# A change to a kernel

A Trainium2 kernel in Tile. Each change is traced through the code before it is run; then its result is given, and at the end why.

## The inputs

From the reference program:

~~~python
D_MODEL = 1024
BATCH = 1
SEQ = 128
DEPTH = 2
DEC_BATCH = 1
DEC_SEQ = 512
PAST_LEN = 128
GRID_W = 64
N_MIXERS = 2
N_MLA = (DEPTH + 1) // 2
N_FOURIER = DEPTH // 2
N_HEADS = 8
QK_NOPE = 128
QK_ROPE = 64
V_DIM = 128
Q_LORA = 512
KV_LORA = 256
AXIS_FREQS = QK_ROPE // 4
ROPE_THETA = 10000.0
N_FGROUPS = 4
FGROUP_DIM = D_MODEL // N_FGROUPS
D_FF = 2816
N_MOD = 9
Q_BLOCK = 128
EPS = 1e-6
ATTN_SCALE = 1.0 / math.sqrt(QK_NOPE + QK_ROPE)
kernel_name = "mla_fnet_macaron_dit_step"
_drawn_inputs = setup_inputs
def setup_inputs(seed: int = 0) -> dict:
    key = jax.random.key(seed)
    ks = jax.random.split(key, 24)
    f32 = jnp.float32
    D = D_MODEL
    nrm = lambda k, shape, s: (jax.random.normal(k, shape, f32) * s)
    return {
        "x_prompt": nrm(ks[0], (BATCH, SEQ, D), 1.0),
        "x_sample": nrm(ks[1], (DEC_BATCH, DEC_SEQ, D), 1.0),
        "cache_ckv": nrm(ks[2], (DEC_BATCH, N_MLA, PAST_LEN, KV_LORA), 1.0),
        "cache_kpe": nrm(ks[3], (DEC_BATCH, N_MLA, PAST_LEN, QK_ROPE), 1.0),
        "c": nrm(ks[4], (DEC_BATCH, D), 1.0),
        "c_ctx": nrm(ks[5], (D,), 1.0),
        "w_mod": nrm(ks[6], (DEPTH, D, N_MOD * D), 0.5 * D ** -0.5),
        "b_mod": nrm(ks[7], (DEPTH, N_MOD * D), 0.01),
        "norm_g": 1.0 + nrm(ks[8], (DEPTH, 3, D), 0.05),
        "ffn_wg": nrm(ks[9], (DEPTH, 2, D, D_FF), D ** -0.5),
        "ffn_wu": nrm(ks[10], (DEPTH, 2, D, D_FF), D ** -0.5),
        "ffn_wd": nrm(ks[11], (DEPTH, 2, D_FF, D), D_FF ** -0.5),
        "mla_w_dq": nrm(ks[12], (N_MLA, D, Q_LORA), D ** -0.5),
        "mla_q_norm": 1.0 + nrm(ks[13], (N_MLA, Q_LORA), 0.05),
        "mla_w_uq": nrm(ks[14], (N_MLA, Q_LORA, N_HEADS * (QK_NOPE + QK_ROPE)), Q_LORA ** -0.5),
        "mla_w_dkv": nrm(ks[15], (N_MLA, D, KV_LORA + QK_ROPE), D ** -0.5),
        "mla_kv_norm": 1.0 + nrm(ks[16], (N_MLA, KV_LORA), 0.05),
        "mla_w_ukv": nrm(ks[17], (N_MLA, KV_LORA, N_HEADS * (QK_NOPE + V_DIM)), KV_LORA ** -0.5),
        "mla_w_o": nrm(ks[18], (N_MLA, N_HEADS * V_DIM, D), (N_HEADS * V_DIM) ** -0.5),
        "fourier_w": nrm(ks[19], (N_FOURIER, D, D), D ** -0.5),
        "fourier_b": nrm(ks[20], (N_FOURIER, D), 0.01),
        "final_norm": 1.0 + nrm(ks[21], (D,), 0.05),
    }
def setup_inputs(seed=0):
    import zlib
    import numpy as np
    out = dict(_drawn_inputs(seed))
    spreads = {}
    factors = {'cache_ckv': 6.644, 'cache_kpe': 8.0, 'b_mod': 3.95, 'mla_q_norm': 8.0, 'fourier_b': 8.0}
    for name, (base, spread) in spreads.items():
        noise = np.random.default_rng([zlib.crc32(name.encode()), seed]).standard_normal(out[name].shape)
        drawn = base * np.exp(spread * noise) if base else spread * noise
        out[name] = __import__('jax').numpy.asarray(drawn.astype(out[name].dtype))
    for name, factor in factors.items():
        out[name] = (out[name] * factor).astype(out[name].dtype)
    return out
~~~

## The kernel

This version passes the check below. Parts that the changes do not touch are left out, as marked.

~~~python
import math
from contextlib import ExitStack
import numpy as np
import concourse.bass as bass
import concourse.tile as tile
from concourse import mybir
from concourse.masks import make_identity
from concourse._compat import with_exitstack
F32 = mybir.dt.float32
F32R = mybir.dt.float32r
I32 = mybir.dt.int32
AF = mybir.ActivationFunctionType
ALU = mybir.AluOpType
AX = mybir.AxisListType
P = 128
D = 1024
KT = D // P
NS = 512
NP = 128
NT = NS + NP
NA = 384
NB = NT - NA
NX = NA + 2
NY = NB + 2
# ... lines 25 to 29 left out
SCALE = 1.0 / math.sqrt(192.0)
UNIT = 2048
RAW = 1024
CHUNKS = (4, 4, 2, 4, 4, 4)
MAGIC = float(0x5F3759DF)
SWAP = [(i + 16) % 32 for i in range(32)]
C_BMOD = 0
C_NG = C_BMOD + 2 * NMOD * KT
C_FN = C_NG + 2 * 3 * KT
C_QN = C_FN + KT
C_KN = C_QN + 4
# ... lines 41 to 47 stand in the diff
    def feed(self, d, H):
        k = self.k
        x = k.xs(d, H)
        if d < KT - 1:
            self.acc[H] = k.add_square(self.acc[H], x, H)
        else:
            self.acc[H] = [self.acc[H], k.add_square(None, x, H)]
        t = k.half(H, F32)
        k.nc.scalar.activation(t, x, AF.Copy, scale=k.cst[:, C_FN + d : C_FN + d + 1])
        self.xg[H].append(t)
    def finish(self, H):
        self.task[H] = self.k.spawn(self.k.final(self.xg[H], self.acc[H], H))
class Units:
    def __init__(self, k):
# ... lines 62 to 74 stand in the diff
        raws = []
        for c in range(0, cols, RAW):
            e = min(RAW, cols - c)
            raw = self.k.raw()
            nc.sync.dma_start(raw[:, :e], ap[:, c : c + e])
# ... lines 80 to 85 stand in the diff
                eng.tensor_tensor(
                    lo[:, c + o : c + o + w],
                    raw[:, o : o + w],
                    hi[:, c + o : c + o + w].bitcast(F32),
                    op=ALU.subtract,
                )
        return hi, lo
    def get(self):
        if not self.ready:
            self.prefetch()
        return self.ready.pop(0).join()
# ... lines 97 to 110 left out
class Norm:
# ... lines 112 to 122 left out
    def feed(self, d, H):
        k = self.k
        if not self.started:
            self.started = True
            k.need_mod((self.l, 3 * self.i), (self.l, 3 * self.i + 1))
        self.scale(d, H)
        if H == self.carrier:
            self.extend(d)
        self.square(d, H)
    def scale(self, d, H):
        k, nc = self.k, self.k.nc
        sc = k.mod[self.l][3 * self.i + 1]
        x = k.xs(d, H)
        hi, lo = (k.tah(), k.tah()) if H == 0 else (k.tbh(), k.tbh())
        for cols, c in k.parts(H):
            s = sc[:, d, c : c + 1]
            nc.scalar.activation(hi[:, cols], x[:, cols], AF.Copy, scale=s)
            k.mark = nc.vector.scalar_tensor_tensor(
                lo[:, cols], x[:, cols], s, hi[:, cols].bitcast(F32), ALU.mult, ALU.subtract
            )
        self.h[H][d] = (hi, lo)
    def extend(self, d):
        nc = self.k.nc
        sh = self.k.mod[self.l][3 * self.i][:, d, :]
        cols = slice(NA, NX) if self.carrier == 0 else slice(NB, NY)
        hi, lo = self.h[self.carrier][d]
        nc.scalar.copy(hi[:, cols], sh)
        nc.gpsimd.tensor_tensor(lo[:, cols], sh, hi[:, cols].bitcast(F32), op=ALU.subtract)
    def square(self, d, H):
        self.acc[H] = self.k.add_square(self.acc[H], self.k.xs(d, H), H, self.adder)
    def finish(self, H):
        self.task[H] = self.k.spawn(self.k.rstd(self.acc[H], H, D, not self.columns, *self.pauses[H]))
    def later(self, H, pace=500):
        self.feeds[H] = self.k.spawn(self.feed_all(H, pace))
    def feed_all(self, H, pace):
        for d in range(KT):
            yield pace
            self.feed(d, H)
        self.finish(H)
    def get(self, H):
        if self.feeds[H] is not None:
            self.feeds[H].join()
        return self.h[H]
    def r(self, H):
        self.get(H)
        return self.task[H].join()
class Kern:
    def __init__(self, tc, ctx, io):
        self.tc = tc
        self.nc = tc.nc
        self.io = io
# ... lines 174 to 177 left out
        self.cpool = ent(tc.tile_pool(name="cst", bufs=1))
        self.apool = ent(tc.tile_pool(name="apool", bufs=40))
        self.bpool = ent(tc.tile_pool(name="bpool", bufs=46))
        self.ppool = ent(tc.tile_pool(name="ppool", bufs=3))
        self.rpool = ent(tc.tile_pool(name="rpool", bufs=3))
        self.wpool = ent(tc.tile_pool(name="wpool", bufs=3))
        self.spool = ent(tc.tile_pool(name="spool", bufs=4))
# ... lines 185 to 190 left out
    def name(self, s):
        self.n += 1
        return f"{s}_{self.n}"
    def raw(self):
        return self.rpool.tile([P, RAW], F32, tag="raw", name=self.name("raw"))
    def ta(self, dt=F32R):
        return self.tah(dt)[:, :NA]
    def tah(self, dt=F32R):
        return self.apool.tile([P, NX], dt, tag="a", name=self.name("a"))
    def tb(self, dt=F32R):
        return self.tbh(dt)[:, :NB]
    def tbh(self, dt=F32R):
        return self.bpool.tile([P, NY], dt, tag="b", name=self.name("b"))
    def half(self, H, dt=F32R):
        return self.ta(dt) if H == 0 else self.tb(dt)
    def small(self, w, dt=F32):
        return self.spool.tile([P, w], dt, tag=f"sm{w}", name=self.name("sm"))
    def bank(self):
        return self.ps1.tile([P, 512], F32, tag="t", name=self.name("t"))
    def bank2(self):
        return self.ps2.tile([P, 1024], F32, tag="s", name=self.name("s"))
    def const(self, shape, name, dt=F32):
        return self.cpool.tile(shape, dt, tag=name, name=name)
    def open_phase(self, name):
        self.phase = self.tc.tile_pool(name=self.name(name), bufs=1)
        return self.phase.__enter__()
# ... lines 217 to 223 left out
    def tick(self, ns):
        self.now += ns
        for t in list(self.tasks):
            while not t.done and t.wake <= self.now:
                t.step()
            if t.done and t in self.tasks:
                self.tasks.remove(t)
    def mm3(self, out, terms, n, first=True, last=True):
        mm = self.nc.tensor.matmul
        end = len(terms) - 1
        for i, ((wh, wl), (xh, xl)) in enumerate(terms):
            mm(out, wh, xh, start=first and i == 0, stop=False)
            mm(out, wh, xl, start=False, stop=False)
            mm(out, wl, xh, start=False, stop=last and i == end)
            if i < end:
                self.tick(3 * n / 2.35)
        self.last = 3 * n / 2.35
    def split(self, src, hi, lo, eng=None):
        self.nc.scalar.copy(hi, src)
        i = (eng or self.nc.vector).tensor_tensor(lo, src, hi.bitcast(F32), op=ALU.subtract)
        if eng is None:
            self.mark = i
        else:
            self.pmark = i
    def add_square(self, acc, src, H, eng=None):
        sq = self.half(H, F32)
        self.nc.scalar.activation(sq, src, AF.Square)
        if acc is None:
            return sq
        i = (eng or self.nc.gpsimd).tensor_tensor(acc, acc, sq, op=ALU.add)
        if eng is None:
            self.pmark = i
        return acc
    def rstd(self, acc, H, dim, bcast=True, lag=6000, gap=4200, copy=True):
        nc = self.nc
        n = NA if H == 0 else NB
        nb = n // P
        accs = acc if isinstance(acc, list) else [acc]
        yield lag
        st = self.bank()
        for j in range(nb):
            for i, a in enumerate(accs):
                nc.tensor.matmul(
                    st[:, j : j + 1],
# ... lines 268 to 273 left out
        nc.vector.tensor_scalar(v, st[:, :nb], 1.0 / dim, EPS, ALU.mult, ALU.add)
        y = self.spool.tile([P, 4], F32, tag="rstd", name=self.name("rstd"), bufs=6)[:, :nb]
# ... lines 276 to 278 left out
        yield max(0, gap - 1500)
        dgs = []
        for j in range(nb):
            dg = self.spool.tile([P, P], F32, tag="dg", name=self.name("dg"), bufs=3)
            nc.vector.tensor_scalar(dg, self.ident, y[:, j : j + 1], None, ALU.mult)
            dgs.append(dg)
        yield min(gap, 1500)
        ps = self.bank()
        for j in range(nb):
            nc.tensor.matmul(ps[:, j * P : (j + 1) * P], self.ones, dgs[j], start=True, stop=True)
        if not copy:
            return ps[:, :n]
        r = self.half(H, F32)
        nc.scalar.copy(r, ps[:, :n])
        return r
    def xs(self, d, H):
        return self.x[d][:, 0:NA] if H == 0 else self.x[d][:, NA:NT]
    def parts(self, H):
        return [(slice(0, NA), 0)] if H == 0 else [(slice(0, P), 0), (slice(P, NB), 1)]
    def mod_finish(self, l, m, ds=slice(0, KT)):
        nc = self.nc
        t = self.mod[l][m]
        o = C_BMOD + (l * NMOD + m) * KT
        b = self.cst[:, o + ds.start : o + ds.stop]
        for c in range(2):
            nc.vector.tensor_tensor(t[:, ds, c], t[:, ds, c], b, op=ALU.add)
            if m % 3 == 1:
                o = C_NG + (l * 3 + m // 3) * KT
                g = self.cst[:, o + ds.start : o + ds.stop]
# ... lines 308 to 317 stand in the diff
            if not self.modpre:
                self.modidle = self.modstop
                if self.modstop:
                    yield 0
                    continue
                self.mod_load()
            (l, m, d), raw = self.modpre.pop(0)
            self.mod_load()
            for c in range(2):
                yield paces[l, m]
                with self.tc.issue_after(self.mark.ins):
                    nc.vector.tensor_tensor_reduce(
                        self.junk,
                        raw,
                        self.crow[:, c * D : (c + 1) * D],
                        1.0,
                        0.0,
                        ALU.mult,
                        ALU.add,
                        self.mod[l][m][:, d, c : c + 1],
                    )
            if d == KT - 1:
                self.mod_finish(l, m)
                self.mod_ready.add((l, m))
    def mod_load(self):
# ... lines 343 to 345 left out
        raw = self.wmt[self.modn % 2]
        self.modn += 1
        self.nc.sync.dma_start(raw, self.io["wm"][l, m * KT + d])
        self.modpre.append(((l, m, d), raw))
# ... lines 350 to 362 left out
        if all(lm in self.mod_ready for lm in lms):
# ... lines 364 to 370 left out
    def keep_warm(self, n):
        ps = self.bank()
        for i in range(n):
            self.nc.tensor.matmul(ps[:, :P], self.ones, self.ones, start=True, stop=True)
    def mod_steps(self, m, d0, nd, tiles, pace):
        nc = self.nc
        w = nd * P // 4
        nb = w // P
        ps = self.bank()
        k = 0
        for t, nk in tiles:
            yield pace
            for i in range(nk):
                for j in range(4):
                    o = i * nd * P + j * w
# ... lines 386 to 393 left out
        row = self.ppool.tile([P, NT], F32, tag="p", name=self.name("row"))
        nc.scalar.copy(row[:, :w], ps[:, :w])
        tr = self.bank()
        for b in range(nb):
            nc.tensor.transpose(tr[:, b * P : (b + 1) * P], row[:, b * P : (b + 1) * P], self.ident)
        for b in range(nb):
            nc.vector.tensor_copy(
                self.mod[0][m][:, d0 + b : d0 + nd : nb, :],
                tr[:, b * P : (b + 1) * P].rearrange("p (j x) -> p j x", x=32)[:, :, 0:2],
            )
        self.mod_finish(0, m, slice(d0, d0 + nd))
    def add_x(self, ps, d, H, gate, nxt=None):
        for cols, c in self.parts(H):
            xd = self.xs(d, H)[:, cols]
            self.mark = self.nc.vector.scalar_tensor_tensor(
                xd, ps[:, cols], gate[:, d, c : c + 1], xd, ALU.mult, ALU.add
            )
        if nxt is not None:
            nxt.feed(d, H)
# ... lines 413 to 428 left out
    def scaled(self, ps, nrm, H):
# ... lines 430 to 432 left out
        bias = None
        if H == nrm.carrier:
            bias = self.spool.tile([P, 2, 2], F32, tag="gub", name=self.name("gub"), bufs=6)
# ... lines 436 to 445 left out
        for cols, c in self.parts(H):
# ... lines 447 to 450 left out
        hi, lo = self.half(H), self.half(H)
        self.split(g, hi, lo)
        return hi, lo
    def gate_up(self, w, nrm, H):
        ps = self.bank2()
        self.products(ps, w, nrm, H, [(k, m) for k in range(KT) for m in range(2)])
        gu, bias = self.scaled(ps, nrm, H)
        return gu, bias
    def gate_up_all(self, ws, nrm, gA, gB, free):
        c = nrm.carrier
        first = []
        for w in ws:
            gu, bias = self.gate_up(w, nrm, 0)
# ... lines 464 to 468 left out
    def gate_up_rest(self, ws, nrm, first, gA, gB, free):
        c = nrm.carrier
        for w, (guA, biasA) in zip(ws, first):
            gu, bias = self.gate_up(w, nrm, 1)
# ... lines 473 to 477 left out
    def down(self, wds, gs, H, gate, nxt=None):
        n = NA if H == 0 else NB
        for d in range(KT):
            ps = self.bank()[:, :n]
            terms = []
# ... lines 483 to 491 left out
    def ffn(self, l, i, nrm, nxt, begin=None):
        gm = (l, 2 if i == 0 else 8)
        gate = self.mod[l][gm[1]]
        u = self.units
        for ch, nf in enumerate(CHUNKS):
            last = ch == len(CHUNKS) - 1
# ... lines 498 to 500 left out
            for q in range(len(gA), nf, 2):
                if last and q == nf - 2:
                    self.mods_stop()
                ws = [u.get() for _ in range(min(2, nf - q))]
# ... lines 505 to 510 left out
    def project(self, w, base, h, H, mt, ext=False):
        n = NX if ext and H == 0 else (NA if H == 0 else NB)
        wh, wl = w
        ps = self.bank()[:, :n]
        nk = len(h)
        terms = []
# ... lines 517 to 523 left out
        ps = self.project(w, 0, nrm.get(H), H, mt, True)
# ... lines 525 to 531 left out
    def rope(self, ps, H, bias=None):
        nc = self.nc
        cos, sin = self.rtab[H]
# ... lines 535 to 543 left out
        nc.vector.tensor_tensor(a, q, cos, op=ALU.mult)
        nc.vector.tensor_tensor(sw, sw, sin, op=ALU.mult)
# ... lines 546 to 548 left out
    def mla(self, nrm, nxt):
        nc = self.nc
        u = self.units
        io = self.io
        gate = self.mod[0][5]
# ... lines 554 to 563 left out
        bias = {}
        cq = [[None] * 4, [None] * 4]
        tcq = [None, None]
        for H in range(2):
# ... lines 568 to 584 left out
        kp = [
            tuple(pool.tile([P, NA], F32R, name=f"kp{i}{H}", tag=f"kp{i}{H}") for H in range(2)) for i in range(2)
# ... lines 587 to 597 left out
        for H in range(2):
# ... lines 599 to 609 left out
        for H in range(2):
# ... lines 611 to 645 left out
        def k_nope(wu, hd):
            kk = []
            for H in range(2):
                tkv[H].join()
                ps = self.bank()[:, :NA]
                terms = []
# ... lines 652 to 660 left out
        def values(wv):
            v = []
            for t in range(6):
                H, c = (0, t * P) if t < 3 else (1, (0, 256, 128)[t - 3])
                ps = self.bank()[:, :256]
                terms = []
# ... lines 667 to 683 left out
        def softmax(sp, ncols, sc):
# ... lines 685 to 691 left out
            rs = self.small(1)
# ... lines 693 to 762 left out
        def prompt_v(st, hd, pt, ot):
            po = self.bank()[:, :P]
# ... lines 765 to 767 left out
        def oproj(ot, wo, H, nxt=None):
            for d in range(KT):
                ps = self.bank()[:, : W[H]]
                terms = []
# ... lines 772 to 793 left out
        def begin(pr):
            wu = u.get()
            S = [[None, None], [None, None]]
            begun.update(wu=wu, S=S)
            for H in range(2):
                rope_q(wu, H, S)
                yield
            q = q_nope(wu, 0, [0])
            yield
            begun["q"] = q + q_nope(wu, 0, [1])
            yield
        for pr in range(4):
            ot = [[(self.ta(), self.ta()), (self.tb(), self.tb())] for _ in range(2)]
            if pr == 0:
                wu = u.get()
                S = [[None, None], [None, None]]
# ... lines 810 to 821 left out
            else:
                wu = u.get()
                S = [[None, None], [None, None]]
# ... lines 825 to 829 left out
            st = {"S": S}
            st["q"], st["k"] = [q0, None], [k0, k1]
            p0 = [scores(st, 0, 0), scores(st, 0, 1)]
            if pr > 0:
                q1 = q_nope(wu, 1)
            else:
                k1 = k_nope(wu, 1)
                u.prefetch()
                st["v"] = values(u.get())
            st["q"][1], st["k"][1] = q1, k1
            t0 = transposed(p0)
            p1 = [scores(st, 0, 2), scores(st, 0, 3)]
            if pr > 0:
                wv = u.get()
                u.prefetch()
                st["v"] = values(wv)
            u.prefetch()
            weighted(st, 0, 0, t0, ot)
            t1 = transposed(p1)
            p2 = [scores(st, 1, 0), scores(st, 1, 1)]
            f(4 if pr else 1)
            weighted(st, 0, 1, t1, ot)
            t2 = transposed(p2)
            p3 = [scores(st, 1, 2), scores(st, 1, 3)]
            f(4 if pr else 1)
            weighted(st, 1, 0, t2, ot)
            t3 = transposed(p3)
            pp = [scores(st, 0, 4), scores(st, 1, 4)]
            f(2 if pr else 1)
            weighted(st, 1, 1, t3, ot)
            f(2 if 0 < pr < 3 else 1)
            tp = [prompt_t(p) for p in pp]
            f(2 if 0 < pr < 3 else 1)
            for hd in range(2):
                prompt_v(st, hd, tp[hd], ot)
            if pr < 3:
                f(100)
            if pr > 0:
                u.prefetch()
            wo = u.get()
            fill += [oproj(ot, wo, H, nxt if pr == 3 else None) for H in range(2)]
        f(100)
        u.prefetch(2)
        self.close_phase()
    def fourier(self, nrm, nxt):
# ... lines 875 to 912 stand in the diff
            r = rl[t]
            ps = self.bank()[:, :256]
            terms = []
            for k in range(2):
                hh, hl = nrm.get(H)[2 * g + k]
                s = slice(k * 256, (k + 1) * 256)
                terms.append(((hh[:, c : c + P], hl[:, c : c + P]), (t1[0][:, s], t1[1][:, s])))
            self.mm3(ps, terms, 256)
            y = nrm.r(H)[:, c // P : c // P + 1]
            if t < 4:
                hi, lo = self.tb(), self.tb()
# ... lines 924 to 1019 stand in the diff
        nc = self.nc
        if H == 0:
            r = yield from self.rstd(acc, H, D, True, 1300, 1600)
            for d in range(KT):
                nc.vector.tensor_tensor(xg[d], xg[d], r, op=ALU.mult)
                nc.sync.dma_start(self.io["o_y"][d][:, :NA], xg[d])
                yield 1000
            return
        r = yield from self.rstd(acc, H, D, True, 0, 0, False)
        outs = [self.raw().rearrange("p (d n) -> p d n", n=NB) for _ in range(2)]
        for d in range(KT):
            out = outs[d // 4]
            nc.vector.tensor_tensor(out[:, d % 4], xg[d], r, op=ALU.mult)
            if d % 2 == 1:
                o = self.io["o_y"][d - 1 : d + 1, :, NA:].rearrange("d p n -> p d n")
                nc.sync.dma_start(o, out[:, d % 4 - 1 : d % 4 + 1])
    def run(self):
        nc = self.nc
        io = self.io
        u = self.units
        for l in range(2):
            for i in range(2):
                if i == 1 and l == 0:
                    u.add(io["dq"][0])
                    u.add(io["dq"][1])
                    u.add(io["dkv"])
                    u.add(io["kpe"], 1024)
                    u.add(io["uq"][0])
                    u.add(io["uv"][0], 512)
                    for p in range(1, 4):
                        if p == 1:
                            u.add(io["uq"][p])
                        u.add(io["wo"][p - 1])
                        if p > 1:
                            u.add(io["uq"][p])
                        u.add(io["uv"][p], 512)
                    u.add(io["wo"][3])
# ... lines 1057 to 1065 stand in the diff
                        u.add(io["gu"][l * 2 + i, j])
                    for j in range(f // 2, (f + nf) // 2):
                        u.add(io["dn"][l * 2 + i, j])
                    f += nf
        self.cst = self.const([P, NCONST], "cst")
        nc.sync.dma_start(self.cst, io["cst"])
        self.x = []
        for d in range(KT):
            t = self.const([P, NT], f"x{d}")
            self.x.append(t)
        self.ones = self.const([P, P], "ones")
        nc.vector.memset(self.ones, 1.0)
        self.mhalf = self.const([P, 4], "mhalf")
        nc.vector.memset(self.mhalf, -0.5)
# ... lines 1080 to 1086 stand in the diff
        nc.scalar.activation(self.cond32.rearrange("p (k c) -> p k c", c=32)[:, :, 0:2], cc, AF.Silu)
        self.mod_ready = set()
        paces = {}
        for l in range(2):
            for m in range(2 if l == 0 else 0, NMOD):
                paces[l, m] = 1300 if (l, m) == (0, 2) else (3800 if l == 0 else 4300)
                for d in range(KT):
                    self.modq.append((l, m, d))
        self.modtask = Task(self, self.mods(paces))
        def mods_on():
            pool = self.open_phase("mods")
            self.crow = pool.tile([P, 2 * D], F32, name=self.name("crow"), tag="crow")
            self.junk = pool.tile([P, D], F32, name=self.name("junk"), tag="junk")
            self.wmt = [pool.tile([P, D], F32, name=self.name("wmt"), tag=f"wmt{i}") for i in range(2)]
# ... lines 1101 to 1107 left out
        def begin(nrm, gA, gB):
            spare = [self.junk, *self.wmt, self.crow[:, :D], self.crow[:, D:]]
            def tiles(src, nk, o, ahead=4):
                n = src.shape[0]
                for q in range(min(ahead, n)):
                    nc.sync.dma_start(spare[(o + q) % 5], src[q])
                def gen():
                    for q in range(n):
                        yield spare[(o + q) % 5], nk
                        if q + ahead < n:
                            nc.sync.dma_start(spare[(o + q + ahead) % 5], src[q + ahead])
                return gen()
            def load_x(ds, cols):
                for d in ds:
                    nc.sync.dma_start(self.x[d][:, cols], io["x"][d][:, cols])
            lower, upper = range(KT // 2), range(KT // 2, KT)
            A, B = slice(0, NA), slice(NA, NT)
            t = tiles(io["wm1"][0], 2, 0)
            load_x(lower, A)
            u.prefetch(2, nc.vector)
# ... lines 1128 to 1131 left out
            for d in lower:
                nrm.scale(d, 0)
            ws = [u.get()]
            ps = [self.bank2(), self.bank2()]
            self.products(ps[0], ws[0], nrm, 0, [(k, m) for m in range(2) for k in lower])
            self.tick(self.last)
            for d in range(KT):
                nrm.square(d, 0)
            ws.append(u.get())
            step = self.spawn(self.mod_steps(1, 4, 4, t, 900))
            nrm.finish(0)
            self.products(ps[1], ws[1], nrm, 0, [(k, m) for m in range(2) for k in lower])
            self.tick(self.last)
            step.join()
            for d in upper:
                nrm.scale(d, 0)
            load_x(range(KT), B)
            u.prefetch()
            first = []
            step = self.spawn(self.mod_steps(0, 0, KT, tiles(io["wm0"], 1, 3), 1200))
            for f in range(2):
                self.products(ps[f], ws[f], nrm, 0, [(k, m) for m in range(2) for k in upper])
                first.append(self.scaled(ps[f], nrm, 0))
                self.tick(self.last)
            for d in range(KT):
                nrm.scale(d, 1)
                nrm.square(d, 1)
            nrm.finish(1)
            ws.append(u.get())
            first.append(self.gate_up(ws[2], nrm, 0))
            self.tick(self.last)
# ... lines 1163 to 1167 left out
            self.gate_up_rest(ws, nrm, first, gA, gB, u.prefetch)
# ... lines 1169 to 1176 left out
        nxt = Norm(self, 0, 1)
        self.ffn(0, 0, nrm, nxt, begin)
        mods_off()
        nrm, nxt = nxt, Norm(self, 0, 2)
        nxt.pauses[0] = (7500, 5500)
        self.mla(nrm, nxt)
        mods_on()
        mods_go()
        nrm, nxt = nxt, Norm(self, 1, 0)
        self.ffn(0, 1, nrm, nxt)
        nrm, nxt = nxt, Norm(self, 1, 1)
        nxt.columns = True
        nxt.pauses = [(6000, 0), (5000, 0)]
        self.mods_start()
        self.ffn(1, 0, nrm, nxt)
        self.modtask.join()
        mods_off()
        nrm, nxt = nxt, Norm(self, 1, 2)
        nxt.adder = nc.vector
        self.fourier(nrm, nxt)
        nrm, nxt = nxt, Final(self)
        self.ffn(1, 1, nrm, nxt)
        for t in nxt.task:
            t.join()
# ... lines 1201 to 1207 stand in the diff
    cols = np.tile(np.arange(64, dtype=np.float32), NS // 64)
    inv = (1.0 / np.power(np.float32(10000.0), np.arange(16, dtype=np.float32) / np.float32(16))).astype(np.float32)
    ang = np.stack([rows[:, None] * inv, cols[:, None] * inv], axis=1).astype(np.float32).astype(f8)
    ang = ang[_TPERM]
    cos = np.ones((64, NT), f8)
    sin = np.zeros((64, NT), f8)
    for a in range(2):
        for h in range(2):
            r = slice(a * 32 + h * 16, a * 32 + h * 16 + 16)
            cos[r, :NS] = np.cos(ang[:, a, :]).T
            sin[r, :NS] = np.sin(ang[:, a, :]).T * (-1.0 if h == 0 else 1.0)
    rope = np.concatenate([np.tile(cos, (2, 1)), np.tile(sin, (2, 1))], axis=1).astype(np.float32)
    k = np.arange(256)
    c1 = np.zeros((256, 256), f8)
# ... lines 1222 to 1235 stand in the diff
    v = v.reshape(-1, P)
    return v.T
def _layout(inputs):
    i = {k: np.asarray(v) for k, v in inputs.items()}
# ... lines 1240 to 1246 stand in the diff
    cst[:, C_FN : C_FN + 8] = _ftiles(i["final_norm"])
    cst[:, C_QN : C_QN + 4] = _ftiles(i["mla_q_norm"])
    cst[:, C_KN : C_KN + 2] = _ftiles(i["mla_kv_norm"])
    cst[:, C_FB : C_FB + 8] = _ftiles(i["fourier_b"])
# ... lines 1251 to 1256 stand in the diff
    a["wm1"] = wm[0, :, D : 2 * D].reshape(KT // 2, 2, P, 2, 512).transpose(3, 0, 2, 1, 4).reshape(2, KT // 2, P, RAW)
    a["wm0"] = wm[0, :, :D].reshape(KT, P, RAW)
    a["wm"] = wm.transpose(0, 2, 1).reshape(2, NMOD * KT, P, D)
    def gu(w):
        return w.reshape(4, KT, P, NF, P).transpose(0, 3, 2, 1, 4)
    a["gu"] = np.stack([gu(i["ffn_wg"]), gu(i["ffn_wu"])], axis=3).reshape(4, NF, P, UNIT)
    a["dn"] = i["ffn_wd"].reshape(4, NF // 2, 2, P, D).transpose(0, 1, 3, 2, 4).reshape(4, NF // 2, P, UNIT)
    def kmaj(w, m):
        return w.reshape(-1, P, m, P).transpose(1, 2, 0, 3)
    dq = kmaj(i["mla_w_dq"][0], 4)
    a["dq"] = dq.reshape(P, 2, UNIT).transpose(1, 0, 2)
    wkv = i["mla_w_dkv"][0]
    a["dkv"] = kmaj(wkv[:, :256], 2).reshape(P, UNIT)
    a["kpe"] = kmaj(np.concatenate([wkv[:, 256:], wkv[:, 256:]], axis=1), 1).reshape(P, 1024)
    uq = i["mla_w_uq"][0].reshape(512, HEADS, 192)
    ukv = i["mla_w_ukv"][0].reshape(256, HEADS, 256)
    uqs, uvs = [], []
    for p in range(4):
        hp = slice(2 * p, 2 * p + 2)
        uqs.append(
            np.concatenate(
                [
                    kmaj(uq[:, hp, :P].reshape(512, 256), 2).reshape(P, 1024),
                    kmaj(uq[:, hp, P:].reshape(512, P), 1).reshape(P, 512),
                    kmaj(ukv[:, hp, :P].reshape(256, 256), 2).reshape(P, 512),
                ],
                axis=1,
            )
        )
        uvs.append(ukv[:, hp, P:].reshape(2, P, 256).transpose(1, 0, 2).reshape(P, 512))
    a["uq"] = np.stack(uqs)
    a["uv"] = np.stack(uvs)
    a["wo"] = i["mla_w_o"][0].reshape(4, 2, P, D).transpose(0, 2, 1, 3).reshape(4, P, UNIT)
    a["rope"] = rope
# ... lines 1291 to 1303 stand in the diff
    a["dftx"] = np.concatenate([dftp, d1[:, :, :P].reshape(P, 256), cos128.reshape(P, 256)], axis=1)
    return {k: np.ascontiguousarray(v) for k, v in a.items()}
_OUTS = {"o_y": (KT, P, NT), "o_ckv": (2, P, P), "o_kpe": (64, P)}
def kernel(**inputs):
    import concourse.bacc as _bacc
    from concourse.bass_utils import run_bass_kernel_spmd as _run
    nc = _bacc.Bacc("TRN2", target_bir_lowering=False, num_devices=1, dynamic_dma_scratch_size=1024)
    arrays, io = {}, {}
    for name, v in _layout(inputs).items():
        arrays[f"in_{name}"] = v
        io[name] = nc.dram_tensor(f"in_{name}", v.shape, mybir.dt.from_np(v.dtype), kind="ExternalInput").ap()
    for name, shape in _OUTS.items():
        io[name] = nc.dram_tensor(f"out_{name}", shape, F32, kind="ExternalOutput").ap()
    with tile.TileContext(nc) as tc:
        backbone(tc, io)
    r = _run(nc, [arrays], core_ids=[0]).results[0]
    y = r["out_o_y"].reshape(D, NT)
# ... lines 1321 to 1327 stand in the diff
~~~

## The check

Each version is built for the chip and then run in the instruction-level simulator with its race detector on. The run must end, and the outputs must be finite and agree with the reference within bounds. A version can fail by a data race, a semaphore race, a deadlock, NaN or inf, wrong values, a read of memory that it has not written, or a refusal by the build. The simulator fills memory that was never written with NaN and refuses most reads of bytes that still belong to an earlier tile. Tile gives a tile its slot at its first write; tiles of one tag take their slots in the order in which the code first writes them, while other ready work may be reordered; a deadlock over slots is found when the kernel is built. The race detector takes semaphore waits and drains, with what follows from them, as order. Queue order serves between TensorE's matmuls and transposes, except in the row-tile case below; on another engine it does not order a compute instruction's write after an earlier compute instruction's read, whatever the distance. It also counts as data races, when nothing orders them, two engines on one PSUM bank and 32-partition quadrant, reads included; two matmuls from different row tiles of one tiling mode into one bank and quadrant; and two Pool instructions in which different Q7 cores both read or both write the same 16 partitions, the cores being counted from each operand's start partition. A wait on an engine's compute instruction covers its earlier compute instructions. Most reads of SBUF or PSUM bytes last written under another tensor's name are refused, padding included.

## Change 1, to the kernel above

~~~diff
--- before.py
+++ after.py
@@ -41,7 +41,10 @@
 C_FB = C_KN + 2
 C_COND = C_FB + KT
 C_MASK = C_COND + 2 * KT
+C_ROW = C_MASK + 1
 NCONST = 256
+NC = 258
+NE = 324
 class Final:
     def __init__(self, k):
         self.k, self.acc, self.task, self.xg = k, [None, None], [None, None], [[], []]
@@ -62,13 +65,13 @@
         self.k = k
         self.todo = []
         self.ready = []
-    def add(self, ap, cols=UNIT):
-        self.todo.append((ap, cols))
+    def add(self, ap, cols=UNIT, fold=False):
+        self.todo.append((ap, cols, fold))
     def prefetch(self, n=1, eng=None):
         for _ in range(n):
             if self.todo:
                 self.ready.append(self.k.spawn(self.load(*self.todo.pop(0), eng or self.k.nc.gpsimd)))
-    def load(self, ap, cols, eng):
+    def load(self, ap, cols, fold, eng):
         nc = self.k.nc
         hi = self.k.wpool.tile([P, UNIT], F32R, tag="whi", name=self.k.name("whi"))
         lo = self.k.wpool.tile([P, UNIT], F32R, tag="wlo", name=self.k.name("wlo"))
@@ -80,6 +83,14 @@
             raws.append((raw, c, e))
         for i, (raw, c, e) in enumerate(raws):
             yield 1500 if i else 4000
+            if fold:
+                f = self.k.foldpool.tile([P, RAW], F32, tag="fold", name=self.k.name("fold"))
+                a, b = raw[:, : RAW // 2], raw[:, RAW // 2 :]
+                mask = self.k.cst[:, C_MASK : C_MASK + 1]
+                nc.vector.tensor_tensor(f[:, : RAW // 2], a, b, op=ALU.add)
+                nc.vector.scalar_tensor_tensor(f[:, RAW // 2 :], a, mask, b, ALU.mult, ALU.subtract)
+                raw = f
+                yield 1000
             nc.scalar.copy(hi[:, c : c + e], raw[:, :e])
             for o in range(0, e, 512):
                 w = min(512, e - o)
@@ -308,10 +319,6 @@
                 nc.vector.scalar_tensor_tensor(t[:, ds, c], t[:, ds, c], 1.0, g, ALU.add, ALU.mult)
         if m % 3 == 2 and m != 5:
             nc.vector.tensor_scalar(t, t, 0.5, None, ALU.mult)
-        if (l, m) == (1, 5):
-            fb = self.cst[:, C_FB : C_FB + KT]
-            for c in range(2):
-                nc.vector.tensor_tensor(self.cfb[:, :, c], t[:, :, c], fb, op=ALU.mult)
     def mods(self, paces):
         nc = self.nc
         while self.modpre or self.modq:
@@ -875,38 +882,45 @@
         nc = self.nc
         u = self.units
         gate = self.mod[1][5]
-        mask = self.cst[:, C_MASK : C_MASK + 1]
         t1 = u.get()
         A1 = {}
         rl = []
-        pool = self.open_phase("fourier")
+        pool = self.foldpool = self.open_phase("fourier")
         z = pool.tile([P, 256], F32, name="fz", tag="fz")
         nc.vector.memset(z, 0.0)
-        fc = pool.tile([P, 6 * P], F32, name="fc", tag="fc")
+        nd = 2 * (NE - NC)
+        fc = pool.tile([P, 4 * P + nd], F32, name="fc", tag="fc")
         nc.sync.dma_start(fc, self.io["dftx"])
-        dftp = fc[:, : 2 * P]
+        dftp = fc[:, :nd]
         cps = self.bank()
         for m in range(2):
             for k in range(2):
                 nc.tensor.matmul(
                     cps[:, m * 8 : (m + 1) * 8],
-                    fc[:, (2 + 2 * m + k) * P : (3 + 2 * m + k) * P],
+                    fc[:, nd + (2 * m + k) * P : nd + (2 * m + k + 1) * P],
                     self.mod[1][3].rearrange("p (g k) c -> p k g c", k=2)[:, k],
                     start=k == 0,
                     stop=k == 1,
                 )
-        cb = [pool.tile([P, 4, 2], F32, name=f"cb{m}", tag=f"cb{m}") for m in range(2)]
-        for m in range(2):
-            for c, n in ((0, NS), (1, NP)):
-                nc.scalar.activation(
-                    cb[m][:, :, c], cps[:, c:8:2], AF.Copy, scale=math.sqrt(n)
-                )
-                if m == 1:
-                    nc.scalar.activation(cb[1][0:1, :, c], cps[0:1, 8 + c : 16 : 2], AF.Copy, scale=math.sqrt(n))
+        cb = pool.tile([P, 4, 2], F32, name="cb", tag="cb")
+        cb128 = pool.tile([P, 2], F32, name="cb128", tag="cb128")
+        nc.vector.memset(cb128, 0.0)
+        for c, n in ((0, NS), (1, NP)):
+            nc.scalar.activation(cb[:, :, c], cps[:, c:8:2], AF.Copy, scale=math.sqrt(n))
+            for g in range(4):
+                rows = slice(32 * g, 32 * g + 3)
+                o = 8 + 2 * g + c
+                nc.scalar.activation(cb128[rows, c : c + 1], cps[rows, o : o + 1], AF.Copy, scale=math.sqrt(n))
         for t in range(5):
             r = pool.tile([P, 256], F32R if t < 4 else F32, name=f"rl{t}", tag=f"rl{t}")
             nc.vector.tensor_copy(r, z)
             rl.append(r)
+        w128 = self.raw()
+        nc.sync.dma_start(w128, self.io["fw128"])
+        whi = self.rpool.tile([P, RAW], F32R, tag="raw", name=self.name("raw"))
+        w128c = pool.tile([P, D], F32R, name="w128c", tag="w128c")
+        nc.scalar.copy(whi, w128)
+        nc.vector.scalar_tensor_tensor(w128c, whi.bitcast(F32), self.cst[:, C_ROW + 1 : C_ROW + 2], w128, ALU.mult, ALU.add)
         late = []
         for t, g in [(t, g) for g in range(4) for t in range(3)] + [(t, g) for g in range(4) for t in (3, 4)]:
             H, c = (0, t * P) if t < 3 else (1, (t - 3) * P)
@@ -924,96 +938,85 @@
                 nc.scalar.activation(hi, ps, AF.Copy, scale=y)
                 self.mark = nc.vector.scalar_tensor_tensor(lo, ps, y, hi.bitcast(F32), ALU.mult, ALU.subtract)
                 A1[t, g] = (hi, lo)
-                late.append((r[:, 32 * g : 32 * g + 1], hi[:, P : P + 1].bitcast(F32)))
-                late.append((r[:, P + 32 * g : P + 32 * g + 1], lo[:, P : P + 1].bitcast(F32)))
+                late.append((r[:, 32 * g : 32 * g + 3], hi[:, P : P + 1].bitcast(F32).to_broadcast([P, 3])))
+                late.append((r[:, P + 32 * g : P + 32 * g + 3], lo[:, P : P + 1].bitcast(F32).to_broadcast([P, 3])))
             else:
                 a = self.tb(F32)
                 nc.scalar.activation(a, ps, AF.Copy, scale=y)
                 A1[t, g] = a
-                late.append((r[:, 32 * g : 32 * g + 1], a[:, P : P + 1]))
+                late.append((r[:, 32 * g : 32 * g + 3], a[:, P : P + 1].to_broadcast([P, 3])))
             self.tick(self.last)
             while len(late) > (4 if (t, g) != (4, 3) else 0):
                 nc.scalar.copy(*late.pop(0))
         u.prefetch()
         ct = u.get()
         st = u.get()
-        NC = 258
-        def tab(w, t, n):
-            return w[0][:, t * n : (t + 1) * n], w[1][:, t * n : (t + 1) * n]
-        def pq(g):
-            pp = self.bank()
-            self.mm3(pp[:, :NC], [(tuple(a[:, :P] for a in A1[t, g]), tab(ct, t, NC)) for t in range(4)], NC)
+        def tab(w, t):
+            return w[0][:, t * NC : (t + 1) * NC], w[1][:, t * NC : (t + 1) * NC]
+        def token_dft(terms, prompt, w, dft):
+            ps = self.bank()
+            self.mm3(ps[:, :NC], [(x, tab(w, t)) for t, x in enumerate(terms)], NC)
             self.tick(self.last)
-            pq = self.bank()
-            self.mm3(pq[:, :256], [(tuple(a[:, P:] for a in A1[t, g]), tab(st, t, 256)) for t in range(4)], 256)
+            nc.tensor.matmul(ps[:, NC:NE], prompt, dft, start=True, stop=True)
+            return ps[:, :NE]
+        def both(ps):
+            hi, lo = self.ta(), self.ta()
+            self.split(ps, hi[:, :NE], lo[:, :NE])
+            return hi[:, :NE], lo[:, :NE]
+        dcos, dsin = dftp[:, : NE - NC], dftp[:, NE - NC :]
+        pr = token_dft([(rl[t][:, :P], rl[t][:, P:]) for t in range(4)], rl[4][:, :P], ct, dcos)
+        rs = self.ppool.tile([P, NT], F32, tag="p", name=self.name("rs"))
+        nc.vector.tensor_tensor(pr[:, 255:322:66], pr[:, 255:322:66], cb128, op=ALU.add)
+        nc.scalar.copy(rs[:, :NE], pr)
+        rhi = self.ta()
+        nc.scalar.copy(rhi[:, :NE], rs[:, :NE])
+        edge = self.ta()[:, :NE]
+        nc.vector.scalar_tensor_tensor(
+            edge, rhi[:, :NE].bitcast(F32), self.cst[:, C_ROW : C_ROW + 1], rs[:, :NE], ALU.mult, ALU.add
+        )
+        even, odd = [], []
+        for g in range(4):
+            pp = token_dft([tuple(a[:, :P] for a in A1[t, g]) for t in range(4)], A1[4, g][:, :P], ct, dcos)
+            nc.vector.tensor_tensor(pp[:, 255:322:66], pp[:, 255:322:66], cb[:, g, :], op=ALU.add)
+            even.append(both(pp))
+            qq = token_dft([tuple(a[:, P:] for a in A1[t, g]) for t in range(4)], A1[4, g][:, P:], st, dsin)
+            odd.append(both(qq))
+        u.prefetch(2)
+        def out(w, d):
+            ps = self.bank2()
+            o = (d % 2) * RAW
+            terms = [[], []]
+            for i, parts in enumerate((even, odd)):
+                for g in range(4):
+                    s = slice(o + (4 * i + g) * P, o + (4 * i + g + 1) * P)
+                    terms[i].append(((w[0][:, s], w[1][:, s]), parts[g]))
+            self.mm3(ps[:, :NE], terms[0], NE, last=False)
+            nc.tensor.matmul(ps[:, :NE], w128c[:, d * P : (d + 1) * P], edge, start=False, stop=True)
             self.tick(self.last)
-            po = self.bank()
-            nc.tensor.matmul(po[:, :P], A1[4, g][:, :P], dftp[:, :P], start=True, stop=True)
-            nc.tensor.matmul(po[:, P:256], A1[4, g][:, P:], dftp[:, P:], start=True, stop=True)
-            return pp, pq, po
-        pr = self.bank()
-        self.mm3(pr[:, :NC], [((rl[t][:, :P], rl[t][:, P:]), tab(ct, t, NC)) for t in range(4)], NC)
-        nc.tensor.matmul(pr[:, 384:512], rl[4][:, :P], dftp[:, :P], start=True, stop=True)
-        rs = self.ppool.tile([P, NT], F32, tag="p", name=self.name("rs"))
-        nc.scalar.copy(rs[:, 0:257], pr[:, 0:257])
-        nc.scalar.copy(rs[:, 257:512], pr[:, 1:256])
-        nc.scalar.copy(rs[:, 512:640], pr[:, 384:512])
-        qms = []
-        for i in range(2):
-            q = pool.tile([P, 260], F32, name=f"qm{i}", tag=f"qm{i}")
-            nc.vector.memset(q[:, 256:257], 0.0)
-            qms.append(q)
-        y = {}
-        for g in range(4):
-            pp, pqs, po = pq(g)
-            qm = qms[g % 2]
-            nc.scalar.activation(qm[:, :256], pqs[:, :256], AF.Copy, scale=mask)
-            qp = self.tb(F32)
-            nc.scalar.activation(qp[:, :P], po[:, P:256], AF.Copy, scale=mask)
-            for s, op, inv in ((0, ALU.subtract, ALU.add), (1, ALU.add, ALU.subtract)):
-                if s == 0:
-                    yt = pool.tile([P, NT], F32, tag="y", name=self.name("y"), bufs=3)
-                else:
-                    yt = self.ppool.tile([P, NT], F32, tag="p", name=self.name("y"))
-                nc.vector.tensor_tensor(yt[:, 0:257], pp[:, 0:257], qm[:, 0:257], op=op)
-                nc.vector.tensor_tensor(yt[:, 257:512], pp[:, 1:256], qm[:, 1:256], op=inv)
-                nc.vector.tensor_tensor(yt[:, 512:640], po[:, :P], qp[:, :P], op=op)
-                if s == 1:
-                    nc.scalar.copy(yt[0:1, :], rs[32 * g : 32 * g + 1, :])
-                nc.vector.tensor_tensor(yt[:, 0:513:512], yt[:, 0:513:512], cb[s][:, g, :], op=ALU.add)
-                hs2 = []
-                for H in range(2):
-                    hi, lo = self.half(H), self.half(H)
-                    self.split(yt[:, :NA] if H == 0 else yt[:, NA:], hi, lo, None if H == 0 else nc.gpsimd)
-                    hs2.append((hi, lo))
-                y[2 * g + s] = hs2
-        u.prefetch(2)
-        def out(w, q, H):
-            n = NA if H == 0 else NB
+            e = self.ta(F32)[:, :NE]
+            nc.scalar.activation(e, ps[:, :NE], AF.Identity, bias=self.cst[:, C_FB + d : C_FB + d + 1])
+            self.mm3(ps[:, 512 : 512 + NE], terms[1], NE)
+            minus, plus = self.ta(F32)[:, :NE], self.ta(F32)[:, :NE]
+            nc.vector.tensor_tensor(minus, e, ps[:, 512 : 512 + NE], op=ALU.subtract)
+            nc.vector.tensor_tensor(plus, e, ps[:, 512 : 512 + NE], op=ALU.add)
+            x = self.x[d]
+            for xc, src, c in (
+                (slice(0, 257), minus[:, :257], 0),
+                (slice(257, NS), plus[:, :255], 0),
+                (slice(NS, NS + 65), minus[:, NC : NC + 65], 1),
+                (slice(NS + 65, NT), plus[:, NC : NC + 63], 1),
+            ):
+                self.mark = nc.vector.scalar_tensor_tensor(
+                    x[:, xc], src, gate[:, d, c : c + 1], x[:, xc], ALU.mult, ALU.add
+                )
+            nxt.feed(d, 0)
+            self.tick(self.last)
+        for q in range(4):
+            w = u.get()
             for j in range(2):
-                with self.tc.issue_after(self.mark.ins):
-                    for cols, c in self.parts(H):
-                        xd = self.xs(2 * q + j, H)[:, cols]
-                        nc.vector.tensor_scalar(xd, xd, self.cfb[:, 2 * q + j, c : c + 1], None, ALU.add)
-                ps = self.bank()[:, :n]
-                terms = []
-                for k in range(KT):
-                    s = slice((j * KT + k) * P, (j * KT + k + 1) * P)
-                    terms.append(((w[0][:, s], w[1][:, s]), y[k][H]))
-                self.mm3(ps, terms, n)
-                self.add_x(ps, 2 * q + j, H, gate, nxt if H == 0 else None)
-                self.tick(self.last)
-        ws = [u.get()]
-        out(ws[0], 0, 0)
-        out(ws[0], 0, 1)
-        u.prefetch()
-        for q in range(1, 4):
-            ws.append(u.get())
-            out(ws[q], q, 0)
+                out(w, 2 * q + j)
+            u.prefetch()
         nxt.finish(0)
-        for q in range(1, 4):
-            out(ws[q], q, 1)
-            u.prefetch()
         nxt.later(1)
         self.close_phase()
     def final(self, xg, acc, H):
@@ -1057,9 +1060,9 @@
                 elif i == 1:
                     u.add(io["dft1"], 512)
                     u.add(io["dftc"], 4 * 258)
-                    u.add(io["dfts"], 1024)
+                    u.add(io["dfts"], 4 * NC)
                     for q in range(4):
-                        u.add(io["fw"][q])
+                        u.add(io["fw"][q], fold=True)
                 f = 0
                 for nf in CHUNKS:
                     for j in range(f, f + nf):
@@ -1080,7 +1083,6 @@
         self.ident = self.const([P, P], "ident")
         make_identity(nc, self.ident)
         self.mod = [[self.const([P, KT, 2], f"mod{l}_{m}") for m in range(NMOD)] for l in range(2)]
-        self.cfb = self.const([P, KT, 2], "cfb")
         self.cond32 = self.tb(F32)
         nc.vector.memset(self.cond32, 0.0)
         cc = self.cst[:, C_COND : C_COND + 2 * KT].rearrange("p (k c) -> p k c", c=2)
@@ -1201,7 +1203,8 @@
 @with_exitstack
 def backbone(ctx, tc, io):
     Kern(tc, ctx, io).run()
-_TPERM = np.concatenate([np.arange(0, 257), np.arange(511, 256, -1)])
+_TPERM = np.concatenate([np.arange(1, 256), [0, 256], np.arange(511, 256, -1)])
+_PPERM = np.concatenate([np.arange(1, 64), [0, 64], np.arange(127, 64, -1)])
 def _tables():
     f8 = np.float64
     rows = np.repeat(np.arange(NS // 64, dtype=np.float32), 64)
@@ -1222,14 +1225,14 @@
     c1[:, 0:129] = np.cos(2 * np.pi * ((k[:, None] * np.arange(129)) % 256) / 256) / 16
     c1[:, 129:256] = np.sin(2 * np.pi * ((k[:, None] * np.arange(1, 128)) % 256) / 256) / 16
     dft1 = c1.reshape(2, P, 256).transpose(1, 0, 2).reshape(P, 512)
-    t = _TPERM
-    ct = np.cos(2 * np.pi * ((t[:, None] * np.arange(258)) % 512) / 512) / math.sqrt(512)
-    st = np.sin(2 * np.pi * ((t[:, None] * np.arange(256)) % 512) / 512) / math.sqrt(512)
-    dftc = ct.reshape(4, P, 258).transpose(1, 0, 2).reshape(P, 4 * 258)
-    dfts = st.reshape(4, P, 256).transpose(1, 0, 2).reshape(P, 1024)
-    tp = np.arange(P)
-    ap = 2 * np.pi * ((tp[:, None] * tp) % P) / P
-    dftp = np.concatenate([np.cos(ap), np.sin(ap)], axis=1) / math.sqrt(P)
+    def dft(perm, n):
+        h = n // 2
+        ang = 2 * np.pi * ((perm[:, None] * perm[: h + 1]) % n) / n
+        c, s = np.zeros((n, h + 2), f8), np.zeros((n, h + 2), f8)
+        c[:, : h + 1], s[:, : h - 1] = np.cos(ang), np.sin(ang)[:, : h - 1]
+        return c / math.sqrt(n), s / math.sqrt(n)
+    dftc, dfts = (x.reshape(4, P, NC).transpose(1, 0, 2).reshape(P, 4 * NC) for x in dft(_TPERM, NS))
+    dftp = np.concatenate(dft(_PPERM, NP), axis=1)
     f4 = np.float32
     return rope, dft1.astype(f4), dftc.astype(f4), dfts.astype(f4), dftp.astype(f4)
 def _ftiles(v):
@@ -1240,7 +1243,7 @@
     rope, dft1, dftc, dfts, dftp = _tables()
     a = {}
     xs = i["x_sample"][0].T[:, _TPERM]
-    a["x"] = np.concatenate([xs, i["x_prompt"][0].T], axis=1).reshape(KT, P, NT)
+    a["x"] = np.concatenate([xs, i["x_prompt"][0].T[:, _PPERM]], axis=1).reshape(KT, P, NT)
     cst = np.zeros((P, NCONST), np.float32)
     cst[:, C_BMOD : C_BMOD + 144] = _ftiles(i["b_mod"])
     cst[:, C_NG : C_NG + 48] = _ftiles(i["norm_g"])
@@ -1251,6 +1254,8 @@
     cst[:, C_COND : C_COND + 16 : 2] = _ftiles(i["c"])
     cst[:, C_COND + 1 : C_COND + 16 : 2] = _ftiles(i["c_ctx"])
     cst[1:, C_MASK] = 1.0
+    cst[1::32, C_ROW] = -1.0
+    cst[2::32, C_ROW + 1] = -1.0
     a["cst"] = cst
     a["crow"] = np.concatenate([i["c"].reshape(-1), i["c_ctx"].reshape(-1)])
     wm = i["w_mod"]
@@ -1291,13 +1296,15 @@
     a["cckv"] = i["cache_ckv"][0, 0].T.reshape(2, P, P).transpose(1, 0, 2).reshape(P, 256)
     kpe = i["cache_kpe"][0, 0].T
     a["ckpe"] = np.concatenate([kpe, kpe], axis=0)
-    rows = np.zeros((KT, P), np.int64)
+    fw = i["fourier_w"][0].reshape(4, 256, KT, P)
+    pair = np.zeros((2, 4, P, KT, P), np.float32)
+    pair[0] = fw[:, :P]
+    pair[1, :, 1:] = fw[:, :P:-1]
+    a["fw"] = pair.transpose(2, 3, 0, 1, 4).reshape(P, 4, UNIT).transpose(1, 0, 2)
+    edge = np.zeros((P, D), np.float32)
     for g in range(4):
-        rows[2 * g] = 256 * g + np.arange(P)
-        rows[2 * g + 1] = 256 * g + (256 - np.arange(P))
-        rows[2 * g + 1, 0] = 256 * g + P
-    fw = i["fourier_w"][0][rows.reshape(-1)]
-    a["fw"] = kmaj(fw, 8).reshape(P, 4, UNIT).transpose(1, 0, 2)
+        edge[32 * g : 32 * g + 3] = i["fourier_w"][0][256 * g + P]
+    a["fw128"] = edge
     a["dft1"], a["dftc"], a["dfts"] = dft1, dftc, dfts
     d1 = dft1.reshape(P, 2, 256)
     cos128 = np.repeat(d1[:, :, P : P + 1], P, axis=2)
@@ -1321,7 +1328,11 @@
     ys = np.zeros((NS, D), np.float32)
     ys[_TPERM] = y[:, :NS].T
     y_sample = ys[None]
-    y_prompt = np.ascontiguousarray(y[:, NS:].T)[None]
-    new_ckv = np.ascontiguousarray(r["out_o_ckv"].reshape(256, P).T)[None, None]
-    new_kpe = np.ascontiguousarray(r["out_o_kpe"].T)[None, None]
+    def prompt(v):
+        out = np.zeros((NP, v.shape[0]), np.float32)
+        out[_PPERM] = v.T
+        return out[None]
+    y_prompt = prompt(y[:, NS:])
+    new_ckv = prompt(r["out_o_ckv"].reshape(256, P))[None]
+    new_kpe = prompt(r["out_o_kpe"])[None]
     return y_prompt, y_sample, new_ckv, new_kpe
~~~

### Trace

1. The hunks, in order.
 - Constants: `C_ROW`, `NC = 258`, `NE = 324`.
 - `Units`: a `fold` flag. `load` forms a+b and mask·a−b in a new `foldpool` tile, tag "fold", 4 KiB.
 - `cfb` removed from `mod_finish` and `run`.
 - `fourier` head: `fc` is 644 wide; `cb`, `cb128`; `w128`, `whi` in tag "raw"; `w128c`.
 - `late`: three columns instead of one.
 - Body: `token_dft`, `both`, `edge`, `even`/`odd` in tag "a", `out` with `bank2`.
 - Host: `_TPERM`, `_PPERM`, the tables, `cst`, `fw`, `fw128`, output unpermuting.

2. Constants. C_NG=144, C_FN=192, C_QN=200, C_KN=204, C_FB=206, C_COND=214, C_MASK=230, so C_ROW=231 and C_ROW+1=232, below 256. Both columns are filled in `_layout` and arrive with the `cst` DMA.

3. Host tables. `_TPERM` is 1..255, 0, 256, 511..257: 255+2+255=512. `_PPERM` is 63+2+63=128. `dft` gives h+2 columns, 258 for n=512 and 66 for n=128. Frequency 0 stands at column h−1, the last column is zero, and the sine table is zero at columns h−1 and h. `dftp` is 132 wide, equal to `nd`=2·(324−258). `dftx` is 132+256+256=644, and `fc` is 512+132=644. `dfts` now has 1032 columns per row: `load` splits them as 1024 and 8, as it does for `dftc`.

4. Does permuting the prompt break anything before fourier? Rope has cos 1 and sin 0 for the prompt, and the sample angles use `ang[_TPERM]`. The attention lines are left out; no printed line shows a position mask for the prompt. `prompt()` puts back y, ckv and kpe as [1,128,...], and the added `[None]` keeps the old rank.

5. The algebra. For feature k, y[k]=P−Q and y[256−k]=P+Q, so the projection is P(W_k+W_{256−k}) − Q(W_k−W_{256−k}). `pair[1,:,1:] = fw[:, :P:-1]` places rows 255..129 at 1..127, and row 0 is zero. Row 0 of the difference is mask·a−b=0, which removes the cos128 column that heads `A1[..., P:]`. Mirrored frequency flips Q. Thus `minus` serves columns 0..256 and `plus[:, :255]` serves tokens 511..257, in that order. The prompt uses 65 and 63. Signs and counts agree.

6. Weight layout. `pair.transpose(2,3,0,1,4)` gives per partition d, half, g, column: 1024 per d, with 512 per half. One raw chunk is therefore one d, and `a`, `b` are its halves. In `out`, `o=(d%2)*RAW` and `(4*i+g)*P` pick the folded half i and group g. For d=7, o=1024 and the last slice ends at 2048=UNIT. Correct.

7. Feature 128. `r[:, 32g:32g+3]` holds three copies, so rows 32g..32g+2 of `pr` are alike and the rest zero. `edge` rows are rs, rs−rhi, rs, rounded to F32R as hi, lo, hi. `w128c` rows are w, w, w−whi, rounded as hi, hi, lo. The sum is hi·hi+lo·hi+hi·lo, the same three products as `mm3`. All other rows are zero: `rl` is copied from `z`, `cb128` is memset, and host `edge` starts as zeros. Every `late` entry is flushed at (4,3), before `pr`.

8. Shift terms. `cps` column 8+2g+c holds the cos128 sum on every partition, because `cos128` is repeated. The ACT writes to `cb128` start at 0, 32, 64 and 96 for 3 partitions. `255:322:66` is columns 255 and 321=258+63, frequency 0 of each stream. The VectorE add has one PSUM input and a 4-byte PSUM output, which the Trainium skill's PSUM page allows. `odd` needs no shift since sin is zero there.

9. Does the second start in `token_dft` damage the first group? The matmul on `ps[:, NC:NE]` starts in the same bank after the first group ended. The Trainium skill's PSUM page says a first matmul clears bits, not data, over the bank; nothing accumulates into `:NC` afterwards. In `out`, the even group closes with the `edge` matmul (stop=True) in bank 0 and the odd group uses 512..835, wholly in bank 1. Both widths are below 512. A Tile dependency separates ACT's read of bank 0 from its writers, and both subtractions read PSUM once.

10. Dtypes. `w128c` and `edge` are both F32R. `A1[4,g]`, `rl[4]` and `dftp` are all F32. `e` takes an [P,1] bias, an activation operand. `minus` and `plus` come from SBUF and PSUM, and `x` is updated from SBUF operands with gate column 0 or 1. Bias is inside the gate product, which replaces `cfb`=gate·fb.

11. Can a fold run before `foldpool` exists? The three units dft1, dftc and dfts precede the fw units and `wpool` has three slots. `foldpool` is set at the head of `fourier`, right after `t1 = u.get()`. The fold code also sits after a `yield 4000`. The ready count at entry is in left-out lines, but prefetch calls after it number 1+2+4, and with three ready at entry they give fw0..fw3 and three next units, as the old 1+2+1+3 did. All fw units are joined before `close_phase`.

12. Slots of "fold", bufs=1. If fw1 and fw2 interleave at `yield 1000`, the later `f` waits for the earlier unit's ACT copies and GpSimd subtractions. Those depend only on the earlier `f` and on `whi`/`wlo`, so they can be scheduled ahead. No cycle.

13. Slots of "raw", bufs=3. `w128` and `whi` may queue behind two raws of an unfinished dfts load; its conversions do not need `w128c`, so they release them. Afterwards `w128c` releases both for the raws of units prefetched later.

14. Slots of "a", bufs=40. The old h[0] is consumed by the end of the A1 loop. At d=7: even and odd 16, `edge` 1, nxt's earlier h 14, accumulator 1, `e`/`minus`/`plus` 3, new hi/lo 2, one square: 38. It fits. Tag "b" loses users.

15. Space of the phase pool: gone are qm (2080), y (7680) and 496 of `fc`; added are 4096 for `w128c`, 4096 for fold and 8 for `cb128`. It shrinks.

16. Next norm. `nxt.feed(d, 0)` follows all four writes of x[d], so it reads updated columns 0..383. `later(1)` follows the loop. The memset of `cb128` and the ACT writes are ordered by Tile.

17. Riskiest access: the folded weights through the single "fold" slot, closed by `raw = f` with both halves written before `nc.scalar.copy(hi..., raw...)`. Remaining doubt lies in left-out attention lines and in `whi.bitcast` and `to_broadcast` at build. No fault was found; the forecast is a pass.

Verdict before the run: it passes the check (chance of passing: 84 in 100).

### Result

The version passed the check. It also gave the right result on a Trainium2 chip.

## Why change 1 passed

A near version deadlocked:

~~~text
DeadlockException: Deadlock detected!
Tile raw_2820_19258 (needed by I-19259, InstDMACopy from kernel.py::82) is waiting for a slot of tag 'raw' of pool 'rpool' (bufs=3); all of that tag's slots are held by raw_2815_19250, raw_2816_19252, raw_2819_19256.
If the tiles on a line above must be live at the same time, raise bufs= for their tag or give some of them another tag.
  line 1324, in kernel: with tile.TileContext(nc) as tc:
~~~

From that version to this one:

~~~diff
--- before.py
+++ after.py
@@ -85,5 +85,5 @@
             yield 1500 if i else 4000
             if fold:
-                f = self.k.raw()
+                f = self.k.foldpool.tile([P, RAW], F32, tag="fold", name=self.k.name("fold"))
                 a, b = raw[:, : RAW // 2], raw[:, RAW // 2 :]
                 mask = self.k.cst[:, C_MASK : C_MASK + 1]
@@ -886,5 +886,5 @@
         A1 = {}
         rl = []
-        pool = self.open_phase("fourier")
+        pool = self.foldpool = self.open_phase("fourier")
         z = pool.tile([P, 256], F32, name="fz", tag="fz")
         nc.vector.memset(z, 0.0)
@@ -916,7 +916,7 @@
             nc.vector.tensor_copy(r, z)
             rl.append(r)
-        w128 = pool.tile([P, D], F32, name="w128", tag="w128")
+        w128 = self.raw()
         nc.sync.dma_start(w128, self.io["fw128"])
-        whi = pool.tile([P, D], F32R, name="w128hi", tag="w128hi")
+        whi = self.rpool.tile([P, RAW], F32R, tag="raw", name=self.name("raw"))
         w128c = pool.tile([P, D], F32R, name="w128c", tag="w128c")
         nc.scalar.copy(whi, w128)
@@ -1002,8 +1002,8 @@
             x = self.x[d]
             for xc, src, c in (
-                (slice(0, 257), plus[:, :257], 0),
-                (slice(257, NS), minus[:, :255], 0),
-                (slice(NS, NS + 65), plus[:, NC : NC + 65], 1),
-                (slice(NS + 65, NT), minus[:, NC : NC + 63], 1),
+                (slice(0, 257), minus[:, :257], 0),
+                (slice(257, NS), plus[:, :255], 0),
+                (slice(NS, NS + 65), minus[:, NC : NC + 65], 1),
+                (slice(NS + 65, NT), plus[:, NC : NC + 63], 1),
             ):
                 self.mark = nc.vector.scalar_tensor_tensor(
~~~

Each fw unit loads two 1024-column raws and must fold each one into `f` before it is converted. A raw is released only after both VectorE ops that write `f` have read it, so the slot for `f` decides whether raws come free.

In the near version `f = self.k.raw()` drew from tag "raw", bufs=3. The message shows raw_2815, raw_2816 and raw_2819 holding all slots, with the DMA in `load` waiting for raw_2820. `load` names `hi` and `lo` before its raws, so the two missing names likely separate two units: two raws of one, then the first and second of the next. These are likely two of the units that `u.prefetch(2)` starts together.

The first unit's `f` comes after raw_2820 in the tag's write order, and raw_2820 needs a raw that only that `f` can release. The cycle closes while building, so nothing reached a chip.

The passing line `f = self.k.foldpool.tile([P, RAW], F32, tag="fold", ...)` takes `f` out of that order. `self.foldpool` is the fourier phase pool. Its single slot returns after the copy to `hi` and the subtractions into `lo`, none of which needs a raw. The rule, first-write order within a tag and a deadlock found at build, comes from the check's text.

The trace in hindsight. The forecast was right. Step 12 decided it: the later `f` waits only for the readers of the earlier one, and those need only that `f` and `whi`/`wlo`. It did not spell out that a raw is freed by the fold, which is what the near version shows.

Two details slip: step 9's "both subtractions" are one subtraction and one addition, each with one PSUM input, and step 15 leaves out the 32 bytes of the dropped second `cb` tile. Recounted, as the steps list them: 38 slots of tag "a" in step 14; 10256 bytes gone against 8200 added in step 15; prefetches 1+2+4 against 1+2+1+3 in step 11.

Step 11's three ready units at entry, step 13's choice of an unfinished dfts load and step 4's absent position mask rest on left-out lines. The pass settles the doubts over `whi.bitcast` and `to_broadcast` at build, and the chip run gave the right result.

To carry over. When a load gains an intermediate tile that must be written before its staging tiles can be released, check whether it shares their tag: with prefetched loads queued ahead, the intermediate can stand behind a DMA that waits for those very slots.
